# A change to a kernel

A Trainium2 kernel in Tile. Each change is traced through the code before it is run; then its result is given, and at the end why.

## The inputs

From the reference program:

~~~python
D_MODEL = 1024
BATCH = 1
SEQ = 1024
DEPTH = 2
D_MIX = D_MODEL
A_HEADS = 4
A_HEAD_DIM = 64
A_WIDTH = A_HEADS * A_HEAD_DIM
CHUNK = 128
B_HEADS = 8
B_HEAD_DIM = 64
B_WIDTH = B_HEADS * B_HEAD_DIM
DILATED_PAIRS = ((128, 1), (512, 4), (2048, 16))
ROT_DIM = B_HEAD_DIM // 4
ROPE_THETA = 500000.0
C_WIDTH = D_MIX - A_WIDTH - B_WIDTH
SSM_GROUP = 16
SSM_GROUPS = C_WIDTH // SSM_GROUP
SSM_STATE = 64
DT_MIN = 0.001
DT_MAX = 0.1
PROJ_WIDTH = 2 * A_WIDTH + 3 * B_WIDTH + C_WIDTH
N_EXPERTS = 16
N_EXPERT_GROUPS = 4
EXPERTS_PER_GROUP = N_EXPERTS // N_EXPERT_GROUPS
TOP_K = 2
D_EXPERT = D_MODEL // 2
MOE_BLOCK = 128
ALPHA = (2.0 * DEPTH) ** 0.25
BETA = (8.0 * DEPTH) ** -0.25
LN_EPS = 1e-5
NEG_INF = -1e30
kernel_name = 'hybrid_gmlp_dilated_s5_moe_deepnorm'
~~~

The reference program's inputs, by name, type and shape:

~~~text
x: float32 [1, 1024, 1024]
c: float32 [1, 1024]
positions: int32 [1, 1024]
ada_w: float32 [2, 1024, 6144]
ada_b: float32 [2, 6144]
w_in: float32 [2, 1024, 2304]
gm_ln_g: float32 [2, 256]
gm_ln_b: float32 [2, 256]
gm_ws: float32 [2, 4, 128, 128]
gm_bs: float32 [2, 4, 128]
ssm_lam_re: float32 [2, 16, 64]
ssm_lam_im: float32 [2, 16, 64]
ssm_log_dt: float32 [2, 16]
ssm_b_re: float32 [2, 16, 64, 16]
ssm_b_im: float32 [2, 16, 64, 16]
ssm_c_re: float32 [2, 16, 16, 64]
ssm_c_im: float32 [2, 16, 16, 64]
ssm_d: float32 [2, 16, 16]
glu_w: float32 [2, 256, 256]
glu_b: float32 [2, 256]
w_out: float32 [2, 1024, 1024]
ln1_g: float32 [2, 1024]
ln1_b: float32 [2, 1024]
router_w: float32 [1024, 16]
router_bias: float32 [16]
exp_w_gate: float32 [2, 16, 1024, 512]
exp_w_up: float32 [2, 16, 1024, 512]
exp_w_down: float32 [2, 16, 512, 1024]
ln2_g: float32 [2, 1024]
ln2_b: float32 [2, 1024]
~~~

## The kernel

This version passes the check below. Parts that the changes do not touch are left out, as marked.

~~~python
import math
from contextlib import ExitStack
import concourse.bass as bass
import concourse.tile as tile
from concourse import mybir
F32 = mybir.dt.float32
F32R = mybir.dt.float32r
I32 = mybir.dt.int32
AF = mybir.ActivationFunctionType
OP = mybir.AluOpType
AX = mybir.AxisListType
PSUM = bass.MemoryType.PSUM
DRAM = bass.MemoryType.DRAM
ET = mybir.EngineType
T, D, DEPTH = 1024, 1024, 2
NT = T // 128
GRP, CH, ST = 16, 16, 64
NE, FE = 16, 512
ALPHA = (2.0 * DEPTH) ** 0.25
# ... lines 20 to 49 left out
class Event:
    def __init__(self, at=None):
        self.at = at
# ... lines 53 to 63 left out
        f, fl, kind = getattr(self._e, name), self._fl, self._kind
# ... lines 65 to 68 left out
class Flow:
    def __init__(self):
        self.now, self.seq, self.idle = 0.0, 0, 0.0
        self.tasks, self.live, self.back, self.key = [], {}, {}, {}
        self.busy = {"act": 0.0, "dve": 0.0, "pool": 0.0, "sp": 0.0, "dma": 0.0}
        self.ready, self.last, self.loose = {}, {}, set()
        self.most, self.has, self.of = {}, {}, {}
# ... lines 76 to 122 left out
    def dma(self, q, out, in_, ins=()):
        t = max(self.busy[q], self._start(q, [in_, *ins], [out]))
        self.busy[q] = t = t + {"sp": 0.06, "act": 0.06, "pool": 1.05}[q]
        n = min(x.shape[0] * _free(x) for x in (out, in_))
        self.busy["dma"] = t = max(self.busy["dma"], t + 0.6) + n * 4 / 345e3
        self._done("dma", [in_, *ins], [out], t + 1.6)
        return t + 1.8
    def pe(self, us, out, ins, first=True):
        t = max(self.now, self._start("pe", ins, [out] if first else []))
        self.idle += t - self.now
        self.now = t = t + us
        self._done("pe", ins, [out], t)
    def on(self, *xs):
        return ("until", max(self.ready[x.tensor.name][0] + 0.2 for x in xs))
    def spawn(self, gen, prio=0):
        t = {"g": gen, "p": prio, "n": self.seq, "at": 0.0, "need": None, "send": None, "done": Event()}
        self.seq += 1
        self.tasks.append(t)
        self.tasks.sort(key=lambda t: (t["p"], t["n"]))
        return t["done"]
    def free(self, *tiles):
        for t in tiles:
            n = t.tensor.name
            k = self.key.pop(n)
            g = self.of.pop(n, None)
            if g:
                self.has[g] -= 1
            self.live[k] -= 1
            self.back.setdefault(k, []).append(self.last.get(n, 0.0))
    def _slots(self, t):
        out = []
        for pl in t["need"][1]:
# ... lines 155 to 158 left out
            out += [(x, i, pl) for i, x in enumerate(sorted(b))]
# ... lines 160 to 171 left out
    def _grant(self, t):
        _, _, shape, dt, m = t["need"]
        got = []
        for at, i, pl in self._slots(t)[:m or 1]:
            pool, tag, bufs = pl[:3]
# ... lines 177 to 180 left out
            tl = pool.tile(shape, dt, name=tag, tag=tag, bufs=bufs)
# ... lines 182 to 190 left out
    def run(self, until):
        while any(e.at is None for e in until):
            soon = None
            for t in self.tasks:
# ... lines 195 to 197 left out
                if w <= self.now:
# ... lines 199 to 201 left out
            else:
# ... lines 203 to 205 left out
                self.idle += soon - self.now
                self.now = soon
                continue
            self._step(t)
    def _step(self, t):
# ... lines 211 to 216 left out
        except StopIteration:
            t["done"].at = self.now
# ... lines 219 to 221 left out
        t["at"] = self.now
        if r[0] == "until":
            t["at"] = max(self.now, r[1])
        elif r[0] != "go":
            t["need"] = r
RAWS, UNITS, CHUNK = 2, 6, 1024
class Unit:
    def __init__(self, src, pools, n=512, after=None):
        self.src, self.pools, self.n, self.after = src, pools, n, after
        self.loaded, self.ready, self.hold, self.scale = Event(), Event(), None, None
    def part(self, w, k):
        return self.tile[:, w, k * self.n:(k + 1) * self.n]
class Trunk:
    def __init__(self, ctx, tc, I, out):
        self.tc, self.nc, self.I, self.out = tc, tc.nc, I, out
        fl = self.fl = Flow()
        self.free = fl.free
        self.v, self.a, self.g = (Eng(fl, e, k) for e, k in (
            (tc.nc.vector, "dve"), (tc.nc.scalar, "act"), (tc.nc.gpsimd, "pool")))
        self.cp = ctx.enter_context(tc.tile_pool(name="consts", bufs=1))
        self.wp = ctx.enter_context(tc.tile_pool(name="w", bufs=1))
        self.ps = ctx.enter_context(tc.tile_pool(name="ps", bufs=1, space=PSUM))
        self.dp = ctx.enter_context(tc.tile_pool(name="dram", bufs=1, space=DRAM))
        self.queue = []
    def pool(self, stack, name, side=None):
        kw = {"side": side} if side else {}
        return stack.enter_context(self.tc.tile_pool(name=name, bufs=1, **kw))
    def bank(self, kinds="B", m=None):
        n = {"A": 3, "B": 2, "Y": 2, "C": 1}
        return ("tile", [(self.ps, "bank" + k, n[k]) for k in kinds], [128, 512], F32, m)
    def tile(self, pool, shape, dt, tag, bufs, m=None):
        return ("tile", [(pool, tag, bufs)], shape, dt, m)
    def dma(self, out, in_, q="sp"):
        {"sp": self.nc.sync, "act": self.nc.scalar, "pool": self.nc.gpsimd}[q].dma_start(out, in_)
        return self.fl.dma(q, out, in_)
# ... lines 257 to 264 left out
    def to_row(self, dst, at, pool, tag):
        t = pool.tile([128, dst.shape[1]], F32, name=tag, tag=tag)
        self.v.tensor_scalar(t, at, 0.0, self.rc["rest"], op0=OP.is_equal, op1=OP.mult)
        self.v.scalar_tensor_tensor(dst, at, -1.0, t, op0=OP.add, op1=OP.add)
    def bcast_load(self, dst, row, q="sp"):
        return self.dma(dst, bass.AP(tensor=row.tensor, offset=row.offset,
                                     ap=[[0, dst.shape[0]], [1, dst.shape[-1]]]), q)
    def calm(self):
        return ("until", self.fl.busy["dve"] - self.slack)
    def split(self, hi, lo, src):
        self.a.activation(hi, src, AF.Copy)
        return self.v.tensor_sub(lo, src, hi.bitcast(F32)) + 0.2
# ... lines 277 to 283 stand in the diff
        v.tensor_scalar(a, var, f ** -2, EPS * f ** -2, op0=OP.mult, op1=OP.add)
        v.tensor_scalar(g, a.bitcast(I32), -0.5, 1595932665.0 - 2.0 ** 31, op0=OP.mult, op1=OP.add)
        z = g.bitcast(F32)
        if n == 1:
            v.tensor_scalar(t, a, z, z, op0=OP.mult, op1=OP.mult)
        else:
            v.tensor_mul(t, a, z)
            v.tensor_mul(t, t, z)
        v.scalar_tensor_tensor(y, t, -k, z, op0=OP.add, op1=OP.mult)
        if n == 1:
            v.tensor_scalar(t, a, y, y, op0=OP.mult, op1=OP.mult)
        else:
            v.tensor_mul(t, a, y)
            v.tensor_mul(t, t, y)
        v.scalar_tensor_tensor(t, t, b, t, op0=OP.add, op1=OP.mult)
        v.scalar_tensor_tensor(y, t, e, y, op0=OP.add, op1=OP.mult)
# ... lines 300 to 309 stand in the diff
                self.a.activation(junk, x, AF.Square, bias=s[:, 1:2], scale=1.0 / 32, accum_out=mv[:, j, 1:2])
                continue
            st = tp.tile([128, nb, 6], F32, name="bn_s", tag="bn_s", bufs=3)
            for k in range(nb):
                self.v.bn_stats(st[:, k], x[:, k * (width // nb):(k + 1) * (width // nb)])
            self.v.bn_aggr(mv[:, j], st.rearrange("p a b -> p (a b)"))
        rs = self.rstd(tp, mv[:, :, 1], n)
        return [(mv[:, j, 0:1], rs[:, j:j + 1]) for j in range(n)]
    def affine(self, dst, x, st, scale, shift, tmp):
        self.v.scalar_tensor_tensor(tmp, x, st[0], scale, op0=OP.subtract, op1=OP.mult)
        self.v.scalar_tensor_tensor(dst, tmp, st[1], shift, op0=OP.mult, op1=OP.add)
    def mm(self, out, l, r, start, stop, us=None, **kw):
        self.nc.tensor.matmul(out, l, r, start=start, stop=stop, **kw)
        n = _free(r)
        if us is None:
            us = n * (1 if l.dtype == F32R and n >= 256 else 4) / 2400
        self.fl.pe(us + 0.003, out, [l, r], start)
    def mm3(self, out, xh, xl, wh, wl, start, stop):
        self.mm(out, xh, wh, start, False)
        self.mm(out, xh, wl, False, False)
        self.mm(out, xl, wh, False, stop)
# ... lines 331 to 334 left out
    def tr4(self, pb, xs):
        for k, x in enumerate(xs):
            self.tr(pb[:, k * 128:k * 128 + 128], x)
# ... lines 338 to 340 left out
    def consts(self):
# ... lines 342 to 347 left out
        J = cp.tile([128, 128], I32, name="J")
# ... lines 349 to 353 left out
        self.ones = cp.tile([128, 128], F32, name="ones")
        v.memset(self.ones, 1.0)
# ... lines 356 to 358 left out
    def masks(self, tp):
        v = self.v
        mk = lambda s, dt=F32: tp.tile([128, 9], dt, name="mk_" + s)
        Di, b, Df, m, t, M = mk("i", I32), mk("b", I32), mk("f"), mk("m"), mk("t"), mk("M")
# ... lines 363 to 371 left out
        v.tensor_scalar(M, m, 0.0, NEG, op0=OP.is_equal, op1=OP.mult)
        v.tensor_scalar(t, m, 2.0, math.log(2.0), op0=OP.is_equal, op1=OP.mult)
        v.tensor_add(M, M, t)
        v.tensor_scalar(t, m, 3.0, math.log(3.0), op0=OP.is_equal, op1=OP.mult)
        v.tensor_add(M, M, t)
        yield self.fl.on(M)
        self.dma(self.dist.rearrange("(p c) -> p c", c=9), M, "act")
    def spread_masks(self, tp):
        R = tp.tile([128, T], F32, name="mk_R")
        self.dma(R, bass.AP(tensor=self.dist.tensor, offset=self.dist.offset, ap=[[1, 128], [1, T]]), "act")
        Xi, X = tp.tile([128, 128], I32, name="mk_xi"), tp.tile([128, 128], F32, name="mk_x")
# ... lines 383 to 385 left out
        for h in range(2):
            pb = yield self.bank()
            self.mm(pb, X, R[:, h * 512:h * 512 + 512], True, True)
            self.a.activation(self.mask[:, h * 4:h * 4 + 4].rearrange("p a b -> p (a b)"), pb, AF.Copy)
            self.free(pb)
    def sincos(self, tp, th, n):
        v = self.v
        mk = lambda s: tp.tile([128, n], F32, name="sc_" + s)
        k, r, s2, s, c, q, a, t = (mk(x) for x in ("k", "r", "z", "s", "c", "q", "a", "t"))
# ... lines 395 to 410 left out
        v.tensor_mul(s2, r, r)
# ... lines 412 to 417 left out
        def poly(dst, cs):
            v.tensor_scalar(dst, s2, cs[-1], None, op0=OP.mult)
            for p in reversed(cs[1:-1]):
                v.scalar_tensor_tensor(dst, dst, p, s2, op0=OP.add, op1=OP.mult)
# ... lines 422 to 435 left out
    def exp(self, tp, x, n, tag):
        v = self.v
        mk = lambda s: tp.tile([128, n], F32, name=f"ex_{s}{tag}")
# ... lines 439 to 452 left out
        b = tp.tile([128, n], I32, name=f"ex_b{tag}")
# ... lines 454 to 467 left out
    def param_loads(self, tp):
        I = self.I
# ... lines 470 to 485 left out
        pb = yield self.bank()
# ... lines 487 to 492 left out
        mk = lambda s: tp.tile([128, 16], F32, name=s)
# ... lines 494 to 563 left out
    def ssm_loads(self, l, tp):
        I = self.I
# ... lines 566 to 574 left out
    def ssm_setup(self, l, tp, B, Cn, Ds):
# ... lines 576 to 578 left out
        pb = yield self.bank()
        for c in range(2):
            self.tr(pb[:, c * 128:c * 128 + 128], Cn[:, c].rearrange("p a b -> p (a b)"))
        C = tl("C", [128, 2, 8, 16])
# ... lines 583 to 594 left out
    def ssm_quarter(self, l, q, tp, Bb, C, Ds):
        v, S = self.v, self.ssm[l][q]
        tl = lambda s, sh: self.tile(tp, sh, F32, "s_" + s, 1)
        g2 = slice(q * 2, q * 2 + 2)
        G = slice(l * 8 + q * 2, l * 8 + q * 2 + 2)
# ... lines 600 to 615 left out
        at = [self.dma(S[:, 3].rearrange("p (c k n) -> p c k n", c=2, k=2),
                       CA[:, :, :, 1:9].rearrange("p a b c d -> p a b (c d)"))]
# ... lines 618 to 642 left out
        pb = yield self.bank()
# ... lines 644 to 648 left out
        sh = [128, 2, 8, 16]
        ub = [self.turn[1][:, c, :, G].rearrange("p k g -> p g k")[:, :, :, None].to_broadcast(sh) for c in range(2)]
        lb = [self.turn[0][:, c, :, G].rearrange("p k g -> p g k")[:, :, None, :].to_broadcast(sh) for c in range(2)]
# ... lines 652 to 659 left out
        I, n = self.I, 2048
# ... lines 661 to 674 left out
        pb = yield self.bank("AY", 4)
# ... lines 676 to 691 left out
        pb = yield self.bank("AY", 4)
# ... lines 693 to 711 left out
        I, cp = self.I, self.cp
# ... lines 713 to 751 left out
        self.ada_ready[l][n].at = t
    def mod(self, tp, l, i, tag):
        t = tp.tile([128, D], F32, name="mod", tag=tag, bufs=1)
        ev = Event()
        def g():
            for n in (2 * i, 2 * i + 1):
                yield ("wait", self.ada_ready[l][n])
# ... lines 759 to 804 left out
    def enter(self, l, tiles, tp, bc):
# ... lines 806 to 810 left out
        if l:
            hs = yield self.tile(tp, [128, D], F32, "t", 2, n)
            junk = hs[-1]
            st = self.stats(tp, xs, D, junk if n > 1 else None)
            for k in ("lg", "lb"):
                yield ("wait", bc[k][1])
# ... lines 817 to 824 left out
        st = self.stats(tp, xs, D, junk if n > 1 else None)
        for k in ("sc", "sh"):
            yield ("wait", bc[k][1])
# ... lines 828 to 859 left out
    def gmlp_setup(self, l, tp):
        I, v = self.I, self.v
        g = self.gm = {}
        mk = lambda s, sh: tp.tile(sh, F32, name="gm_" + s, tag="gm_" + s)
        wt, bs, lg, lb = (mk(*a) for a in (("wt", [128, 4, 128]), ("bs", [128, 4]), ("lg", [128, 256]), ("lb", [128, 256])))
# ... lines 865 to 871 left out
        pb = yield self.bank()
# ... lines 873 to 876 left out
        self.pa_open.at = self.fl.now
    def gmlp(self, l, i, pb):
        yield ("wait", self.pa_open)
        v, g, tp = self.v, self.gm, self.pa
# ... lines 881 to 899 left out
        at = yield self.tile(tp, [128, 2, 256], F32R, "at", 2)
# ... lines 901 to 912 left out
        t = yield self.tile(tp, [128, 256], F32, "st", 2)
# ... lines 914 to 943 left out
    def rotate(self, i, pb, scale, tp, dst=None):
        v = self.v
        q = yield self.tile(tp, [128, 512], F32, "q", 2)
        self.a.activation(q, pb, AF.Copy, scale=scale)
# ... lines 948 to 976 left out
    def s5_quarter(self, l, q, U, Y, sp, ends):
        v = self.v
        fl = lambda a: a.rearrange("p a b -> p (a b)")
        mk = lambda n, sh: self.tile(sp, sh, F32, n, 2)
        sq = [128, 2, 2, 128]
        yield ("wait", self.ssm_ready[l][q])
        M = yield ("tile", [(self.wp, "wu", UNITS)], [128, 4, 512], F32, None)
# ... lines 984 to 988 left out
        pb = yield self.bank("YA")
# ... lines 990 to 1022 left out
        pb = yield self.bank("YA", 2)
# ... lines 1024 to 1038 left out
    def s5(self, l, U, stack):
        I, v = self.I, self.v
        tp = self.pool(stack, "s5", "right")
# ... lines 1042 to 1053 left out
        for h in range(2):
            yT = U[:, h * 8:h * 8 + 8].rearrange("p g (j t) -> p (g j) t", t=8)
            yf.append(yT.rearrange("p j t -> p (j t)"))
            for q in range(2):
                pb = yield self.bank()
                self.tr4(pb, [Y[:, q * 4 + k, h * 128:h * 128 + 128] for k in range(4)])
                t = self.a.activation(yT[:, :, q * 4:q * 4 + 4].rearrange("p j t -> p t j"),
                                      pb.rearrange("p (t j) -> p t j", t=4), AF.Copy)
# ... lines 1062 to 1065 left out
        for m in range(2):
            for nn in range(2):
                w = slice(nn * 512, nn * 512 + 512)
                pb = yield self.bank("YA")
                for k in range(2):
                    self.mm(pb, gw[:, k, m * 128:m * 128 + 128], yf[k][:, w], k == 0, k == 1)
                sg = yield self.tile(sp, [128, 512], F32, "sg", 1)
                self.a.activation(sg, pb, AF.Sigmoid, bias=gb[:, m:m + 1])
# ... lines 1074 to 1083 left out
        self.c_ready.at = t
    def attend(self, l, i, pr, kT, vt, oT, tp):
        v, n, qt = self.v, i + 1, self.q[i]
        M = self.mask[:, 8 - n:].rearrange("p a b -> p (a b)")
        ch = [(c, min(4, n - c) * 128) for c in range(0, n, 4)]
        slot = yield ("tile", self.slots, [128, 4, 512], F32, None)
        P = self.loose(slot)
        self.late_left -= 1
        if self.late_left == 2:
            self.late.at = self.fl.now
        small = lambda s, k: tp.tile([128, k, 2], F32, name=s, tag=s, bufs=12)
        mx, sm = small("mx", 2), small("sm", 3)
        for j, (c, w) in enumerate(ch):
            pb = yield self.bank("AY", 2)
            for a in range(2):
                r = slice(a * 64, a * 64 + 64)
                self.mm(pb[a][:, :w], qt[r, pr], kT[r, pr, c * 128:c * 128 + w], True, True, w * 2 / 2400)
            for a in range(2):
                t = v.tensor_tensor_reduce(P[:, j * 2 + a, :w], pb[a][:, :w], M[:, c * 128:c * 128 + w], -1.0,
# ... lines 1103 to 1106 left out
        at = []
        for j, (c, w) in enumerate(ch):
            for a in range(2):
                p = P[:, j * 2 + a, :w]
                at.append(0.2 + self.a.activation(p, p, AF.Exp, bias=mx[:, len(ch) - 1, a:a + 1], scale=-1.0,
# ... lines 1112 to 1119 left out
        self.a.activation(rb, rs[:, :, None].to_broadcast([128, 2, 64]), AF.Copy)
        po, b = None, self.fl.busy
        for j, (c, w) in enumerate(ch):
            yield ("until", at[j * 2 + 1])
            PT = yield self.tile(tp, [128, 512], F32, "PT", 6, 2)
            for a in range(2):
                pt = PT[a]
                pb = yield self.bank()
                self.tr4(pb, [P[:, j * 2 + a, k * 128:k * 128 + 128] for k in range(w // 128)])
                if b["dve"] + 0.3 < b["act"]:
                    v.tensor_copy(pt[:, :w], pb[:, :w])
                else:
                    self.a.activation(pt[:, :w], pb[:, :w], AF.Copy)
# ... lines 1133 to 1136 left out
            if po is None:
                yield self.fl.on(rb)
                rt = yield self.tile(tp, [128, 128], F32, "rt", 2)
                pb = yield self.bank()
                self.mm(pb[:, 0:128], rb.rearrange("p a b -> p (a b)"), self.ident, True, True)
                self.a.activation(rt, pb[:, 0:128], AF.Copy)
                self.free(pb, rb)
            yield self.fl.on(*PT)
            if po is None:
                po = yield self.bank("CY")
            for k in range(w // 128):
                for a in range(2):
                    hd = pr * 2 + a
                    self.mm(po[a * 64:a * 64 + 64, 0:128], vt[:, c + k, hd * 64:hd * 64 + 64],
# ... lines 1151 to 1153 left out
        v.tensor_mul(oT[:, pr], po[:, 0:128], rt)
        self.free(po, rt)
# ... lines 1156 to 1165 left out
    def attention(self, l, kT, vt, tp):
        ends = []
        for i in range(NT):
            yield ("wait", self.q_ready[i])
            oT = yield self.tile(tp, [128, 4, 128], F32, "oT", 2)
            ends += [self.fl.spawn(self.attend(l, i, pr, kT, vt, oT, tp), 4) for pr in range(4)]
        for e in ends:
            yield ("wait", e)
    def route_consts(self, tp):
        nc, cp, v = self.nc, self.cp, self.v
        mk = lambda s, sh, dt=F32: cp.tile(sh, dt, name="rc_" + s)
        c = self.rc = {}
        it = tp.tile([128, 256], I32, name="rc_it")
        def iota(s, sh, pattern, base=0, mult=0):
            n = 1
            for d in sh[1:]:
                n *= d
            nc.gpsimd.iota(it[:, :n] if len(sh) == 2 else it[:, :n].rearrange("p (a b) -> p a b", a=sh[1]),
                           pattern=pattern, base=base, channel_multiplier=mult)
            t = c[s] = mk(s, sh)
            v.tensor_copy(t if len(sh) == 2 else t.rearrange("p a b -> p (a b)"), it[:, :n])
# ... lines 1187 to 1189 left out
        nc.gpsimd.iota(it.rearrange("p (a b) -> p a b", a=NE), pattern=[[1, NE], [-1, NE]], base=0, channel_multiplier=0)
        c["lt"] = mk("lt", [128, NE, NE], mybir.dt.bfloat16)
        v.tensor_scalar(c["lt"].rearrange("p a b -> p (a b)"), it, 0.0, TINY, op0=OP.is_le, op1=OP.mult)
        c["strict"] = mk("strict", [128, 128])
        v.tensor_sub(c["strict"], self.upper, self.ident)
        c["cb"] = mk("cb", [128, 2, 15])
        at = 1
        for p, n in enumerate(CAPS):
            v.memset(c["cb"][:, 1, p:p + 1], 128.0 * at)
# ... lines 1199 to 1205 stand in the diff
        for s in ("sc", "rank"):
            r[s] = mk(s, [128, NT, NE])
        r["e"] = mk("e", [128, NT, 2, NE])
        r["cnt"] = mk("cnt", [128, NE])
        r["wts"] = mk("wts", [128, NT, 2])
        r["idx"] = mk("idx", [128, NBLK], I32)
        r["i0"] = mk("i0", [128, 1])
        r["idx0"] = mk("idx0", [128, 1], I32)
        r["wsl"] = mk("wsl", [128, NBLK])
        r["ord"] = mk("ord", [128, 15], I32)
        r["ovx"] = mk("ovx", [128, NOVER], I32)
        r["nov"] = mk("nov", [128, 1], I32)
    def w_out(self, l):
# ... lines 1219 to 1221 left out
        for k, u in enumerate(units):
            u.scale = (gates[k // 4], k % 4 == 3)
        def load():
            for m, g in enumerate(gates):
                g.tile = yield self.tile(self.cp, [128, 512], F32, "ada_w", 3)
                yield ("wait", self.ada_ready[l][4 + m])
                c0 = 2 * D + m * 512
                g.ready.at = self.bcast_load(g.tile, self.modrow[l, c0:c0 + 512])
        self.fl.spawn(load(), 0)
        return units
    def mix(self, l, i, units, last):
        for e in (self.a_ready[i], self.b_ready[i], self.c_ready):
            yield ("wait", e)
        if i:
            yield ("wait", self.mp_open)
            x = yield self.tile(self.mp, [128, D], F32, "mx", 5)
        else:
            x = None
        m = yield ("tile", self.mslots, [128, 2, D], F32R, None)
# ... lines 1241 to 1248 left out
        self.fl.spawn(self.mix_main(l, i, units, m, x, last), 5)
    def mix_x(self, l, i, x):
        self.dma(x, self.I["x"][0, i * 128:i * 128 + 128] if l == 0 else self.xres[i * 128:i * 128 + 128])
    def mix_main(self, l, i, units, m, x, last):
        pb = []
        m4 = m.rearrange("p a (k t) -> p a k t", k=8)
        for hf in range(2):
            b = yield self.bank("A")
# ... lines 1257 to 1259 left out
                yield ("wait", u.ready)
                for k in range(2):
                    kk = kh * 2 + k
                    self.mm3(b, m4[:, 0, kk], m4[:, 1, kk], u.part(0, k), u.part(1, k), kk == 0, kk == 7)
                if last:
                    self.free(u.tile)
                if kh % 2:
                    yield ("go",)
        self.free(m)
# ... lines 1269 to 1274 stand in the diff
        tp, bc = self.mp, self.mbc
        if x is None:
            x = yield self.tile(tp, [128, D], F32, "mx", 5)
            self.mix_x(l, i, x)
        yield self.fl.on(x, *pb)
        for hf in range(2):
# ... lines 1281 to 1328 stand in the diff
        v.tensor_tensor(d, x[:, :, None, :].to_broadcast([128, n, m, m]), x[:, :, :, None].to_broadcast([128, n, m, m]),
                        op=OP.subtract)
        v.tensor_tensor(d, d, lt, op=OP.is_ge)
        v.tensor_reduce(r, d, AX.X, OP.add)
    def choose(self, j, tp):
        v, c, r = self.v, self.rc, self.rt
        mk = lambda s, *n: tp.tile([128, *n], F32, name="ch_" + s, tag="ch_" + s, bufs=1)
        sc, e12 = r["sc"][:, j:j + 4], r["e"][:, j:j + 4]
        if j == 0:
            v.memset(r["cnt"], 0.0)
        sel, ri, rg = mk("sel", 4, NE), mk("ri", 16, 4), mk("rg", 4, 4)
        row = lambda x: x[:, None, :].to_broadcast([128, 4, x.shape[1]])
        s4 = lambda x: x.rearrange("p t (g j) -> p (t g) j", g=4)
        v.tensor_add(sel, sc, row(c["rb"]))
# ... lines 1343 to 1349 left out
        gb = gm[:, :, None].to_broadcast([128, 16, 4])
        mem = mk("mem", 4, NE)
        v.scalar_tensor_tensor(s4(mem), ri, 2.0, gb, op0=OP.is_lt, op1=OP.mult)
        yield self.fl.on(mem)
        pr = yield self.bank()
        self.mm(pr[:, 0:64], c["strict"], mem.rearrange("p t e -> p (t e)"), True, True, 0.2)
        self.mm(pr[:, 64:128], self.ones, mem.rearrange("p t e -> p (t e)"), True, True, 0.2)
# ... lines 1357 to 1362 left out
        n, rank = mk("n", 4, NE), r["rank"][:, j:j + 4]
# ... lines 1364 to 1372 left out
        p0 = yield self.bank()
        for k in range(0, 4, 2):
            oh = tp.tile([128, 2, 128], F32, name="ch_oh", tag="ch_oh", bufs=2)
            v.tensor_tensor(oh, c["i128"][:, None, :].to_broadcast([128, 2, 128]),
                            z[:, k:k + 2, None].to_broadcast([128, 2, 128]), op=OP.is_equal)
            yield self.fl.on(oh)
            for q in range(2):
                self.mm(p0[:, 0:1], oh[:, q], c["tok"][:, j + k + q:j + k + q + 1], k + q == 0, k + q == 3, 0.11)
# ... lines 1381 to 1386 left out
        self.chosen[j // 4].at = self.fl.now
        w, d, x = r["wts"][:, j:j + 4], mk("dn", 4), mk("x", 4, 2, NE)
        v.tensor_mul(x, e12, sc[:, :, None, :].to_broadcast([128, 4, 2, NE]))
# ... lines 1390 to 1392 left out
        v.tensor_mul(w, w, d[:, :, None].to_broadcast([128, 4, 2]))
    def place(self, tp):
        v, c, r = self.v, self.rc, self.rt
        mk = lambda s, sh, dt=F32: tp.tile(sh, dt, name="pl_" + s, tag="pl_" + s)
        tmp = lambda sh: tp.tile(sh, F32, name="pl_tmp", tag="pl_tmp%d" % (math.prod(sh) > 128 * 256), bufs=1)
        cnt = r["cnt"]
        n = NE - 1
        pos = mk("pos", [128, 1, n])
        self.ranks(pos, cnt[:, None, 1:NE], tmp([128, 1, n, n]))
        pos = pos[:, 0]
        P, PT = mk("P", [128, n, n]), tmp([128, n, 2, n])
        v.tensor_tensor(P, pos[:, :, None].to_broadcast([128, n, n]),
                        c["i128"][:, None, 0:n].to_broadcast([128, n, n]), op=OP.is_equal)
        cb = mk("cb", [128, NE, 2])
        v.memset(cb[:, 0, 0:1], 128.0)
        v.memset(cb[:, 0, 1:2], 0.0)
        v.tensor_mul(PT, P[:, :, None, :].to_broadcast([128, n, 2, n]), c["cb"][:, None].to_broadcast([128, n, 2, n]))
        v.tensor_reduce(cb[:, 1:NE], PT, AX.X, OP.add)
        yield ("until", self.fl.busy["dve"] - 1.0)
        cap, base = cb[:, :, 0], cb[:, :, 1]
        ov, nb, ovo = mk("ov", [128, NE]), mk("nb", [128, NE]), mk("ovo", [128, NE])
        ovi = mk("ovi", [128, NE], I32)
# ... lines 1415 to 1420 left out
        big = tmp([128, NE, NE])
        v.scalar_tensor_tensor(big, c["lt"], 0.0, nb[:, None, :].to_broadcast([128, NE, NE]), op0=OP.is_equal, op1=OP.mult)
        v.tensor_reduce(ovo, big, AX.X, OP.add)
        d2 = mk("d2", [128, NE])
# ... lines 1425 to 1428 left out
        sl, s2 = mk("sl", [128, NT, NE]), mk("s2", [128, NT, NE])
        bc = lambda t: t[:, None, :].to_broadcast([128, NT, NE])
        v.tensor_tensor(sl, r["rank"], bc(cap), op=OP.is_ge)
        v.tensor_add(s2, r["rank"], bc(base))
        v.tensor_mul(sl, sl, bc(d2))
        v.tensor_add(sl, sl, s2)
        sf, x = mk("sf", [128, 2 * NT]), tmp([128, NT, 2, NE])
        v.tensor_mul(x, sl[:, :, None, :].to_broadcast([128, NT, 2, NE]), r["e"])
        v.tensor_reduce(sf, x.rearrange("p t k e -> p (t k) e"), AX.X, OP.add)
        yield ("until", self.fl.busy["dve"] - 1.0)
        bi, bf, wf = mk("bi", [128, 16], I32), mk("bf", [128, 16]), mk("wf", [128, 16])
# ... lines 1440 to 1445 left out
        v.tensor_mul(gt, P.rearrange("p e q -> p q e"), c["i128"][:, None, 1:NE].to_broadcast([128, n, n]))
        v.tensor_reduce(fo, gt, AX.X, OP.add)
        v.tensor_copy(r["ord"], fo)
        self.ord_ready.at = self.fl.on(r["ord"])[1]
        pb = yield self.bank("YC")
        for i in range(0, 16, 4):
            oh = yield self.tile(tp, [128, 4, 128], F32, "pl_oh", 1)
            ob = yield self.tile(tp, [128, 4, 2, NBLK], F32, "pl_ob", 2)
            four = lambda x, n: x[:, i:i + 4, None].to_broadcast([128, 4, n])
            tok = c["tok"][:, i // 2:i // 2 + 2, None, None].to_broadcast([128, 2, 2, NBLK])
            v.tensor_tensor(oh, c["i128"][:, None, :].to_broadcast([128, 4, 128]), four(wf, 128), op=OP.is_equal)
            v.tensor_tensor(ob[:, :, 1], c["i128"][:, None, :NBLK].to_broadcast([128, 4, NBLK]), four(bf, NBLK),
# ... lines 1458 to 1462 left out
            for k in range(4):
                self.mm(pb[:, :2 * NBLK], oh[:, k], ob[:, k].rearrange("p a b -> p (a b)"),
                        i + k == 0, i + k == 15, 0.13)
            self.free(oh, ob)
        at = mk("at", [128, NBLK])
        v.tensor_copy(at, pb[:, :NBLK])
        self.to_row(r["idx"], at, tp, "pl_t")
        self.idx_ready.at = self.fl.on(r["idx"])[1]
        v.tensor_copy(r["wsl"], pb[:, NBLK:2 * NBLK])
        self.wsl_ready.at = self.fl.on(r["wsl"])[1]
        self.free(pb)
        ic, b3, of = mk("ic", [128, NE]), tmp([128, NOVER, NE]), mk("of", [128, NOVER])
# ... lines 1475 to 1513 left out
        ev.tile = xT
        ev.at = self.fl.on(xT)[1]
    def block(self, l, b, units, xe, last, tp):
# ... lines 1517 to 1519 left out
        pb = []
# ... lines 1521 to 1546 left out
        hT = yield self.tile(tp, [128, 2, 4, 128], F32R, "hT", 2)
# ... lines 1548 to 1571 left out
    def over(self, l, n):
        nc, v, tc, I, r = self.nc, self.nc.vector, self.tc, self.I, self.rt
        with ExitStack() as stk:
            tp = self.pool(stk, "over", "right")
            mk = lambda s, sh, dt=F32, b=1: tp.tile(sh, dt, name="ov_" + s, tag="ov_" + s, bufs=b)
            with tc.For_i(0, n, 1) as i:
# ... lines 1578 to 1590 left out
                bank = lambda: self.ps.tile([128, 512], F32, name="bankB", tag="bankB", bufs=2)
                def tr4(pb, xs):
                    for k, x in enumerate(xs):
                        nc.tensor.transpose(pb[:, k * 128:k * 128 + 128], x, self.ident)
# ... lines 1595 to 1615 left out
                hT = mk("hT", [128, 4, 128])
# ... lines 1617 to 1630 left out
                nc.gpsimd.indirect_dma_start(out=self.xa[l][:, :], in_=y, in_offset=None, compute_op=OP.add,
                                             out_offset=bass.IndirectOffsetOnAxis(ap=ix, axis=0))
    def leave(self, l, tiles, tp, bc):
        xs = yield self.tile(tp, [128, D], F32, "x", NT, len(tiles))
        for i, x in zip(tiles, xs):
            self.dma(x, self.xa[l][i * 128:i * 128 + 128])
        yield self.fl.on(*xs)
        st = self.stats(tp, xs, D, tp.tile([128, D], F32, name="junk", tag="junk", bufs=1) if len(xs) > 1 else None)
        for i, x, t in zip(tiles, xs, st):
            self.affine(x, x, t, bc["lg"][0], bc["lb"][0], x)
# ... lines 1641 to 1643 left out
    def prep(self, st, tp, loads, sets):
        yield from self.masks(tp)
        yield from self.ssm_params(tp, *loads)
        st.close()
        with ExitStack() as st:
            yield from self.spread_masks(self.pool(st, "mk", "right"))
        with ExitStack() as st:
            rp = self.pool(st, "rc", "right")
# ... lines 1652 to 1659 left out
        with ExitStack() as st:
            yield from self.ssm_setup(0, self.pool(st, "setup", "right"), *sets)
        with ExitStack() as st:
            z = self.pool(st, "zero", "right").tile([128, D], F32, name="zero")
            self.g.memset(z, 0.0)
            yield self.fl.on(z)
            for t in (*self.xa, *self.h2):
                self.dma(t[T:T + 128], z)
        self.slack = 0.0
    def emit(self):
        fl, dp = self.fl, self.dp
        self.modrow = dp.tile([DEPTH, 6 * D], F32, name="modrow")
        two = lambda n, sh: [dp.tile(sh, F32, name=f"{n}{l}") for l in range(DEPTH)]
        self.sd = two("sd", [T, 256])
        self.mixT = [dp.tile([2, D, T], F32, name=f"mixT{l}") for l in range(DEPTH)]
        self.xa, self.h2 = two("xa", [T + 128, D]), two("h2", [T + 128, D])
        self.xres = dp.tile([T, D], F32, name="xres")
        self.dist = dp.tile([128 * 9], F32, name="dist")
        self.ssm = [[dp.tile([128, 4, 512], F32, name=f"ssm{l}{q}") for q in range(4)] for l in range(DEPTH)]
        self.ssm_ready = [[Event() for q in range(4)] for l in range(DEPTH)]
        self.ada_ready = [[Event() for n in range(12)] for l in range(DEPTH)]
        self.wpools, self.raws = [(self.wp, "wu", UNITS)], [(self.wp, "raw", RAWS)]
        fl.most = {"w": 6, "x": 2, "m": 1}
# ... lines 1683 to 1689 left out
    def front(self, l):
        I = self.I
# ... lines 1692 to 1694 left out
        self.bc = bc = {}
        if l:
            bc["lg"], bc["lb"] = self.row(ln, I["ln2_g"][l - 1], "lg"), self.row(ln, I["ln2_b"][l - 1], "lb")
            bc["sc"], bc["sh"] = self.mod(ln, l, 1, "sc"), self.mod(ln, l, 0, "sh")
        else:
            bc["sc"], bc["sh"] = ((ln.tile([128, D], F32, name=n), Event()) for n in ("sc", "sh"))
    def layer(self, l):
        fl, dp, I = self.fl, self.dp, self.I
        ev = lambda n=NT: [Event() for _ in range(n)]
        self.a_ready, self.b_ready, self.q_ready, self.k_ready = ev(), ev(), ev(), ev()
        self.hT_ready, self.s_ready, self.mix_done, self.chosen = ev(), ev(), ev(), ev(2)
        self.c_ready, self.b_left, self.left, self.late_left = Event(), [4] * NT, [4, 4], 4 * NT
        self.pa_open, self.kq_open, self.at_open, self.s5_go = ev(4)
        self.hT, self.q = [None] * NT, [None] * NT
        ra, lu, lk, pa_s, kq_s, at_s = (ExitStack() for _ in range(6))
        self.slots = [(self.pool(ra, "hT", "right"), "hT", NT)]
        self.wslots, self.xslots, self.mslots = ([(*self.slots[0], g)] for g in ("w", "x", "m"))
        ln, bc = self.ln, self.bc
        if l == 0:
            st, sb = ExitStack(), ExitStack()
            sets = self.ssm_loads(0, self.pool(sb, "ssm_in", "right"))
            tp = self.pool(st, "prm", "right")
            loads = self.param_loads(tp)
        ins = [fl.spawn(self.enter(l, t, ln, bc), 2 if t[0] > 1 else -2) for t in ((0,), (1,), (2, 3), (4, 5), (6, 7))]
        uv, us, ua = self.w_first
        uk, uq = self.w_in(l, 1024), self.w_in(l, 512)
        if l == 0:
            fl.spawn(self.ada_first(), -1)
            self.weights([u for us in self.w_first for u in us] + uk + uq)
            fl.spawn(self.ada([(0, n) for n in range(4, 12)], self.hT_ready[1]), 4)
            prep = fl.spawn(self.prep(st, tp, loads, sets), 4)
        else:
            fl.spawn(self.ada([(1, n) for n in range(6, 10)], Event(0.0)), 4)
# ... lines 1728 to 1731 left out
        task = lambda to, f, *a: to.append(fl.spawn(f(*a), 3))
# ... lines 1733 to 1744 left out
        m1 = fl.spawn(first(), 5)
        m2 = fl.spawn(second(), 5)
        mk = fl.spawn(keys(), 5)
        mq = fl.spawn(queries(), 5)
        def left():
# ... lines 1750 to 1755 left out
            self.kq_open.at = fl.now
# ... lines 1757 to 1760 left out
        fl.spawn(self.gmlp_setup(l, pa), 1)
        fl.spawn(left(), 0)
        if l == 0:
            fl.run([prep])
            sb.close()
        U = self.loose(self.pool(lu, "U", "right").tile([128, 16, 128], F32, name="U"))
        with ExitStack() as st:
            fl.run([fl.spawn(self.s_turn(l, U, self.pool(st, "S0", "right")), 1)])
        fl.run([fl.spawn(self.s5(l, U, lk), 3)])
        lk.close()
        lu.close()
# ... lines 1772 to 1778 stand in the diff
        self.weights(uo)
        def out():
            for i in range(NT):
                yield from self.mix(l, i, uo, i == NT - 1)
        fl.spawn(out(), 2)
        fl.run([self.kq_open])
        fl.run([fl.spawn(self.attention(l, self.kT, self.vt, self.att), 2), mq])
        fl.run(qk)
        fl.run(self.b_ready)
# ... lines 1788 to 1790 left out
        mx_s = ExitStack()
        mp = self.mp = self.pool(mx_s, "mix", "right")
        self.mp_open.at = fl.now
        bc = self.mbc = {k: (mp.tile([128, D], F32, name=k), Event()) for k in ("lg", "lb", "sc", "sh")}
        def rows():
            for k, r in (("lg", I["ln1_g"][l]), ("lb", I["ln1_b"][l])):
                bc[k][1].at = self.bcast_load(bc[k][0], r)
            for k, i in (("sc", 4), ("sh", 3)):
                for n in (2 * i, 2 * i + 1):
# ... lines 1800 to 1805 stand in the diff
        for u in ue[0][2:]:
            u.hold = self.normed
        for us in ue[1:]:
            for u in us:
                u.hold = self.idx_ready
        self.weights([u for p in order for u in ue[p + 1]])
        fl.run(self.chosen)
        fl.run(self.mix_done)
        mx_s.close()
        if l:
            self.wpools.append((self.pool(lk, "wx", "left"), "wu", 1))
        with ExitStack() as st:
            tp = self.pool(st, "exp", "right")
# ... lines 1819 to 1821 left out
            e = fl.spawn(self.place(self.pool(pl_s, "place", "right")), 0)
            self.idx0_ready.at = fl.on(self.rt["idx0"])[1]
            ends = []
            for p in order:
                n, b = (1, 0) if p < 0 else (CAPS[p], 1 + sum(CAPS[:p]))
                for k in range(n):
                    xe = Event()
                    fl.spawn(self.gather(l, b + k, xe, tp), 3 if b + k else -1)
                    ends.append(fl.spawn(self.block(l, b + k, ue[p + 1], xe, k == n - 1, tp), 5))
            fl.run([e])
            pl_s.close()
            nov = self.nc.values_load(self.rt["nov"][0:1, 0:1], min_val=0, max_val=NOVER)
            if l == 0:
                tp1 = self.pool(pl_s, "setup1", "right")
                ends.append(fl.spawn(self.ssm_setup(1, tp1, *self.ssm_loads(1, tp1)), 4))
# ... lines 1837 to 1849 left out
        else:
            with ExitStack() as st:
                ln = self.pool(st, "ln", "left")
                bc = {"lg": self.row(ln, I["ln2_g"][l], "lg"), "lb": self.row(ln, I["ln2_b"][l], "lb")}
                self.over(l, nov)
                fl.run([fl.spawn(self.leave(l, t, ln, bc), 2) for t in ((0,), (1,), (2, 3), (4, 5), (6,), (7,))])
_INS = ["x", "c", "positions", "ada_w", "ada_b", "w_in", "gm_ln_g", "gm_ln_b", "gm_ws", "gm_bs",
        "ssm_lam_re", "ssm_lam_im", "ssm_log_dt", "ssm_b_re", "ssm_b_im", "ssm_c_re", "ssm_c_im",
        "ssm_d", "glu_w", "glu_b", "w_out", "ln1_g", "ln1_b", "router_w", "router_bias",
        "exp_w_gate", "exp_w_up", "exp_w_down", "ln2_g", "ln2_b"]
def kernel(**inputs):
# ... lines 1861 to 1864 left out
    arrays, I = {}, {}
    for name in _INS:
        a = np.ascontiguousarray(inputs[name])
        arrays[f"in_{name}_dram"] = a
        I[name] = nc.dram_tensor(f"in_{name}_dram", a.shape, mybir.dt.from_np(a.dtype), kind="ExternalInput").ap()
    out = nc.dram_tensor("out_0_dram", (1, T, D), F32, kind="ExternalOutput").ap()
# ... lines 1871 to 1876 left out
~~~

## The check

Each version is built for the chip and then run in the instruction-level simulator with its race detector on. The run must end, and the outputs must be finite and agree with the reference within bounds. A version can fail by a data race, a semaphore race, a deadlock, NaN or inf, wrong values, a read of memory that it has not written, or a refusal by the build. The simulator fills memory that was never written with NaN and refuses most reads of bytes that still belong to an earlier tile. Tile gives a tile its slot at its first write; tiles of one tag take their slots in the order in which the code first writes them, while other ready work may be reordered; a deadlock over slots is found when the kernel is built. The race detector takes semaphore waits and drains, with what follows from them, as order. Queue order serves between TensorE's matmuls and transposes, except in the row-tile case below; on another engine it does not order a compute instruction's write after an earlier compute instruction's read, whatever the distance. It also counts as data races, when nothing orders them, two engines on one PSUM bank and 32-partition quadrant, reads included; two matmuls from different row tiles of one tiling mode into one bank and quadrant; and two Pool instructions in which different Q7 cores both read or both write the same 16 partitions, the cores being counted from each operand's start partition. A wait on an engine's compute instruction covers its earlier compute instructions. Most reads of SBUF or PSUM bytes last written under another tensor's name are refused, padding included.

## Change 1, to the kernel above

~~~diff
--- before.py
+++ after.py
@@ -277,7 +277,7 @@
     def rstd(self, tp, var, n=1):
         v = self.v
         mk = lambda s, dt=F32, b=2: tp.tile([128, n], dt, name="rs_" + s, tag=f"rs_{s}{n}", bufs=b)
-        a, g, t, y = mk("a"), mk("g", I32), mk("t"), mk("y", F32, 3)
+        a, g, t, y = mk("a"), mk("g", I32), mk("t"), mk("y", F32, 8)
         c2, k = 0.703952253, 2.38924456
         b, e = -1.25 / 0.375 / c2 ** 2, 1.875 / 0.375 / c2 ** 4
         f = 0.375 * c2 ** 5
@@ -300,10 +300,10 @@
         return y
     def stats(self, tp, xs, width, junk=None):
         n, nb = len(xs), max(1, width // 512)
-        mv = tp.tile([128, n, 2], F32, name="bn_m", tag=f"bn_m{n}", bufs=3)
+        mv = tp.tile([128, n, 2], F32, name="bn_m", tag=f"bn_m{n}", bufs=8)
         for j, x in enumerate(xs):
             if junk is not None and (j or n == 1):
-                s = tp.tile([128, 2], F32, name="bn_a", tag="bn_a", bufs=2)
+                s = tp.tile([128, 2], F32, name="bn_a", tag="bn_a", bufs=4)
                 self.a.activation(junk, x, AF.Copy, accum_out=s[:, 0:1])
                 self.a.activation(s[:, 1:2], s[:, 0:1], AF.Copy, scale=-1.0 / (32 * D))
                 self.a.activation(mv[:, j, 0:1], s[:, 0:1], AF.Copy, scale=1.0 / D)
@@ -1199,7 +1199,7 @@
             at += n
             v.memset(c["cb"][:, 0, p:p + 1], 128.0 * n)
         c["rw"] = mk("rw", [128, 8, NE])
-        self.dma(c["rw"], self.I["router_w"].rearrange("(k p) e -> p k e", p=128))
+        self.dma(c["rw"], self.I["router_w"].rearrange("(p k) e -> p k e", k=8))
         c["rb"] = mk("rb", [128, NE])
         self.bcast_load(c["rb"], self.I["router_bias"])
         r = self.rt = {}
@@ -1269,6 +1269,42 @@
         if last:
             self.mixed.at = self.fl.now
         self.fl.spawn(self.mix_tail(l, i, pb, x, last), 2)
+    def router_setup(self, l, tp):
+        v, I = self.v, self.I
+        C, M = tp.tile([128, 4, 8], F32, name="rw_c"), tp.tile([128, 8, 4, NE], F32, name="rw_m")
+        S = self.rsum = tp.tile([128, 4, NE], F32, name="rw_s")
+        col = lambda x: x.rearrange("(p k) -> p k", k=8)
+        for n in range(6, 10):
+            yield ("wait", self.ada_ready[l][n])
+        for q, x in enumerate((I["ln1_g"][l], I["ln1_b"][l], self.modrow[l, 4 * D:5 * D], self.modrow[l, 3 * D:4 * D])):
+            self.dma(C[:, q], col(x))
+        yield self.fl.on(C)
+        v.tensor_mul(C[:, 0:2], C[:, 0:2], C[:, 2:3].to_broadcast([128, 2, 8]))
+        v.tensor_mul(M, self.rc["rw"][:, :, None, :].to_broadcast([128, 8, 4, NE]),
+                     C.rearrange("p q k -> p k q")[:, :, :, None].to_broadcast([128, 8, 4, NE]))
+        yield self.fl.on(M)
+        pb = yield self.bank("YC")
+        for k in range(8):
+            self.mm(pb[:, 0:4 * NE], self.ones, M[:, k].rearrange("p q e -> p (q e)"), k == 0, k == 7, 0.2)
+        self.a.activation(S.rearrange("p q e -> p (q e)"), pb[:, 0:4 * NE], AF.Copy)
+        self.free(pb)
+        self.rw = M[:, :, 0]
+        self.rw_ready.at = self.fl.on(S)[1]
+    def logits(self, x, ev, tp):
+        yield ("wait", self.rw_ready)
+        xv = x.rearrange("p (f k) -> p k f", k=8)
+        p = yield self.bank("YC")
+        for q in range(2):
+            hT = yield self.tile(tp, [128, 512], F32, "mhT", 2)
+            pb = yield self.bank()
+            self.tr4(pb, [xv[:, q * 4 + k] for k in range(4)])
+            self.a.activation(hT, pb, AF.Copy)
+            self.free(pb)
+            yield self.fl.on(hT)
+            for k in range(4):
+                self.mm(p[:, 0:NE], hT[:, k * 128:k * 128 + 128], self.rw[:, q * 4 + k], q + k == 0, q + k == 4, 0.2)
+            self.free(hT)
+        ev.bank, ev.at = p, self.fl.now
     def mix_tail(self, l, i, pb, x, last):
         v = self.v
         yield ("wait", self.mp_open)
@@ -1281,48 +1317,44 @@
             w = slice(hf * 512, hf * 512 + 512)
             v.scalar_tensor_tensor(x[:, w], x[:, w], ALPHA, pb[hf], op0=OP.mult, op1=OP.add)
         self.free(*pb)
+        ev = Event()
+        self.fl.spawn(self.logits(x, ev, tp), 2)
         yield ("wait", bc["lg"][1])
         yield ("wait", bc["lb"][1])
+        xa = yield self.tile(tp, [128, D], F32, "mxa", 2)
         yield self.fl.on(x)
-        self.affine(x, x, self.stats(tp, [x], D)[0], bc["lg"][0], bc["lb"][0], x)
-        yield self.fl.on(x)
-        xa = yield self.tile(tp, [128, D], F32, "mxa", 2)
+        s1 = self.stats(tp, [x], D)[0]
+        self.affine(xa, x, s1, bc["lg"][0], bc["lb"][0], xa)
+        yield self.fl.on(xa)
+        yield ("wait", ev)
         if last:
-            st = self.stats(tp, [x], D)
-            self.a.activation(xa, x, AF.Copy, scale=ALPHA)
+            s2 = self.stats(tp, [xa], D)[0]
         else:
-            st = self.stats(tp, [x], D, xa)
-            self.a.activation(xa, x, AF.Copy, scale=ALPHA)
-            yield self.fl.on(st[0][1])
+            s2 = self.stats(tp, [xa], D, x)[0]
+            yield self.fl.on(s2[1])
+        S, t = self.rsum, tp.tile([128, NE], F32, name="mlg", tag="mlg", bufs=3)
+        v.scalar_tensor_tensor(t, S[:, 0], s1[0], ev.bank[:, 0:NE], op0=OP.mult, op1=OP.subtract)
+        self.free(ev.bank)
+        v.scalar_tensor_tensor(t, t, s1[1], S[:, 1], op0=OP.mult, op1=OP.subtract)
+        v.scalar_tensor_tensor(t, S[:, 2], s2[0], t, op0=OP.mult, op1=OP.add)
+        v.scalar_tensor_tensor(t, t, s2[1], S[:, 3], op0=OP.mult, op1=OP.subtract)
+        self.a.activation(self.rt["sc"][:, i], t, AF.Sigmoid, scale=-1.0)
         yield ("wait", bc["sc"][1])
         yield ("wait", bc["sh"][1])
-        self.affine(x, x, st[0], bc["sc"][0], bc["sh"][0], x)
+        self.affine(x, xa, s2, bc["sc"][0], bc["sh"][0], x)
         if last:
             self.normed.at = self.fl.on(x)[1]
+        self.a.activation(xa, xa, AF.Copy, scale=ALPHA)
         yield self.fl.on(xa)
         self.dma(self.xa[l][i * 128:i * 128 + 128], xa)
         self.free(xa)
-        yield self.fl.on(x)
-        self.h2_at = self.dma(self.h2[l][i * 128:i * 128 + 128], x)
-        p = yield self.bank("YC")
-        for q in range(2):
-            hT = yield self.tile(tp, [128, 512], F32, "mhT", 2)
-            pb = yield self.bank()
-            self.tr4(pb, [x[:, (q * 4 + k) * 128:(q * 4 + k + 1) * 128] for k in range(4)])
-            self.a.activation(hT, pb, AF.Copy)
-            self.free(pb)
-            yield self.fl.on(hT)
-            for k in range(4):
-                self.mm(p[:, 0:NE], hT[:, k * 128:k * 128 + 128], self.rc["rw"][:, q * 4 + k],
-                        q + k == 0, q + k == 4, 0.2)
-            self.free(hT)
-        self.free(x)
-        self.a.activation(self.rt["sc"][:, i], p[:, 0:NE], AF.Sigmoid)
-        self.free(p)
-        self.mix_done[i].at = self.fl.now
         self.left[i // 4] -= 1
         if not self.left[i // 4]:
             self.fl.spawn(self.choose(i // 4 * 4, tp), 1)
+        yield self.fl.on(x)
+        self.h2_at = self.dma(self.h2[l][i * 128:i * 128 + 128], x)
+        self.free(x)
+        self.mix_done[i].at = self.fl.now
     def ranks(self, r, x, d):
         v, (n, m) = self.v, x.shape[1:]
         lt = self.rc["lt"][:, :m, :m][:, None].to_broadcast([128, n, m, m])
@@ -1772,7 +1804,7 @@
         self.att = self.pool(at_s, "att", "right")
         self.at_open.at = fl.now
         uo = self.w_out(l)
-        self.mp_open, self.late, self.normed, self.mixed = ev(4)
+        self.mp_open, self.late, self.normed, self.mixed, self.rw_ready = ev(5)
         fl.spawn(self.ada([(1, n) for n in (range(6) if l == 0 else (10, 11))], self.mixed), 4)
         for u in uo[4:]:
             u.after = self.late
@@ -1800,6 +1832,7 @@
                     yield ("wait", self.ada_ready[l][n])
                 bc[k][1].at = self.bcast_load(bc[k][0], self.modrow[l, i * D:(i + 1) * D])
         fl.spawn(rows(), 4)
+        fl.spawn(self.router_setup(l, mp), 2)
         self.ord_ready, self.idx_ready, self.idx0_ready, self.wsl_ready = ev(4)
         ue = [self.expert_units(l, p) for p in range(-1, 15)]
         order = [-1] + ORDER
~~~

### Trace

1. The hunks, in order.
- `rstd`: tag `rs_y{n}` goes from 3 to 8 bufs.
- `stats`: `bn_m{n}` 3 to 8 bufs, `bn_a` 2 to 4.
- `c["rw"]` load: feature index becomes `p*8+k`; shape stays [128, 8, 16].
- New `router_setup`: tiles `rw_c`, `rw_m`, `rw_s` in `mp`, four DMAs, one bank of "YC", event `rw_ready`.
- New `logits`: transposes of strided views of `x`, tag `mhT`, banks "B" and "YC".
- `mix_tail`: first norm writes `xa`, `x` serves as junk, logits are rebuilt in `mlg` from `ev.bank` and `S`, `choose` is spawned before the `h2` store.
- `layer`: event `rw_ready`, spawn of `router_setup`.

2. Algebra. With x raw, xa = (x−m1)·r1·g + b and h = (xa−m2)·r2·sc + sh. C rows are g, b, sc (`modrow` 4D:5D, as `("sc", 4)`) and sh (3D:4D, as `("sh", 3)`). `tensor_mul(C[:, 0:2], ...)` gives g·sc and b·sc. S0..S3 are sums over all features of g·sc·W, b·sc·W, sc·W, sh·W; `ones` sums over p and the eight matmuls over k. L = x·(g·sc·W). The four ops give t1 = S0·m1 − L; t2 = r1·t1 − S1 = −(xa·sc·W); t3 = S2·m2 + t2; t4 = r2·t3 − S3 = −logit. `scale=-1.0` restores the sign. `affine` multiplies by `scale` directly, and both paths take the same `modrow` columns, so the two forms agree.

3. Layouts. `xv[:, k]` holds feature f·8+k at column f; transposed, partition f holds feature f·8+k. `self.rw[:, k]` holds feature p·8+k at partition p, and `col` uses the same split. For q=1, k=3: `xv[:, 7]` meets `self.rw[:, 7]`. They match. The only printed reader of `rc["rw"]` is now `router_setup`.

4. Operands. `xv[:, k]` is an fp32 SBUF operand with element step 8 inside the partition, ending at element 127·8+7 = 1023. `self.rw[:, k]` is 16 contiguous floats at offset 64k of M. The product into M uses 3 free dims; `C.rearrange("p q k -> p k q")` leaves dim 0 alone. The first `mlg` op has one PSUM tensor input, `ev.bank`, within the limit of one that the Trainium skill's "PSUM — Partial Sum Buffer" sets. `col(x)` DMAs move 8 contiguous floats per partition. Output 4·16 = 64 columns fits a bank.

5. Flags in `logits`. Start `q + k == 0` holds only at (0,0). Stop `q + k == 4` holds only at (1,3), since q=0 reaches 3. One group of eight, alone in bank `p`. In `router_setup`, start at k=0 and stop at k=7.

6. Who writes before each read? `C` gets four DMAs, one per q, after waits on `ada_ready[l][6..9]`, the chunks covering columns 3072 to 5119. `M` and `S` are written whole. `self.rsum` is read after `yield ("wait", ev)`, and `ev.at` is set only at the end of `logits`, which begins with the wait on `rw_ready`. So `S` and `self.rw` belong to the current layer when traced. `ev.bank` is set on the same line as `ev.at`.

7. Is `x` overwritten before the transposes read it? `self.stats(tp, [xa], D, x)` writes `x` as junk on ScalarE, and the second `affine` writes it on VectorE. Both are traced after `yield ("wait", ev)`, hence after both `tr4` calls. Tile records the write after those reads and places the semaphore. The transposes are traced after the residual add, as the spawn follows it. `activation(xa, xa, scale=ALPHA)` is traced after the `affine` that reads `xa`, so `h` uses the unscaled value and the store gets ALPHA·xa. `xa` and `x` are freed after their DMAs.

8. Slot cycles on tags outside the flow's accounting: `bn_m1`, `rs_y1` (8), `bn_a` (4), `mlg` (3). Each tail now holds s1 across yields until the `mlg` ops and takes two tiles of `bn_m1` and of `rs_y1`. A tail cannot call `stats` before it has `mxa`, which has 2 slots and is freed after the last use of s1 and s2. At most two tails hold statistics. For a later tile to need tail A's s1 slot early, at least eight later allocations must come before A's `mlg` ops, with all eight slots held at once. A's own s2 is one; seven more need four other tails to pass through the second `mxa` slot while A waits on `ev`. Tasks sort by `(t["p"], t["n"])`, so A's `logits` is served ahead of later ones; that overtaking does not arise. s2's last reader is the second `affine`, behind waits on `sc` and `sh` that hold both tails alike. `mlg` is written and read with no yield between.

9. Bank cycle. "YC" has 3 banks. `logits(i)` keeps one until tail i frees `ev.bank`, and tail i needs `mxa` first. Can banks be held by tails without `mxa` while both `mxa` holders have no bank? Tail i spawns `logits(i)` and requests `mxa` after the `lg`/`lb` waits, so both queues are in tile order. Before `rw_ready` no `logits` takes a bank, since the wait precedes the request, and `router_setup` gets its bank. At release, tiles 0, 1, 2 take the three banks; 0 and 1 hold `mxa`, finish, and free both. In a middle trip, holders i and i+1 are the oldest, so their `logits` were served first. For tile 7 no competitor remains. `choose` takes `self.bank()`, kind B, freed without `mxa`. The bodies of `_grant` and `run` are partly left out.

10. Does `rw_ready` depend on tails? For l=0 chunks 4 to 11 are spawned on `hT_ready[1]`; for l=1 chunks 6 to 9 on `Event(0.0)`. `rows()` waits on the same chunks. Neither needs a tail.

11. Earlier `choose`. It reads `r["sc"][:, j:j+4]`; each tail decrements `left` after tracing its sigmoid, so all four are traced. `h2` gathers are spawned after `fl.run(self.mix_done)`, and `mix_done[i]` is still set after the `h2` DMA. The removed block's waits on `x`, `hT` reappear in `logits`. `mx_s.close()` follows `mix_done`, after every reader of M and S.

12. Space in `mp`, per partition: C 128 B, M 8·4·16·4 = 2048 B, S 256 B, `mlg` 3·64 B, statistics a few hundred bytes. About 3 KiB; the total cannot be formed from the printed lines.

13. Numerics. S0·m1 − L subtracts a mean term from an fp32 sum; rounding is of fp32 order. A near tie in routing could flip, possible but unlikely.

14. Weighing. No fault is certain. Possible ones, in order of meeting: a space refusal at build from 3 KiB more, then a routing flip. The riskiest new access is the junk write into `x` while TensorE transposes it; `yield ("wait", ev)` closes it. The version should pass.

Verdict before the run: it passes the check (chance of passing: 77 in 100).

### Result

The version passed the check.

## Why change 1 passed

A near version deadlocked:

~~~text
DeadlockException: Deadlock detected!
Tile bn_m_5637 (needed by I-5641, InstActivation from kernel.py::66) is waiting for a slot of tag 'bn_m1' of pool 'mix' (bufs=3); all of that tag's slots are held by bn_m_5523, bn_m_5542, bn_m_5602.
If the tiles on a line above must be live at the same time, raise bufs= for their tag or give some of them another tag.
  line 1904, in kernel: with tile.TileContext(nc) as tc, ExitStack() as ctx:
~~~

From that version to this one:

~~~diff
--- before.py
+++ after.py
@@ -278,5 +278,5 @@
         v = self.v
         mk = lambda s, dt=F32, b=2: tp.tile([128, n], dt, name="rs_" + s, tag=f"rs_{s}{n}", bufs=b)
-        a, g, t, y = mk("a"), mk("g", I32), mk("t"), mk("y", F32, 3)
+        a, g, t, y = mk("a"), mk("g", I32), mk("t"), mk("y", F32, 8)
         c2, k = 0.703952253, 2.38924456
         b, e = -1.25 / 0.375 / c2 ** 2, 1.875 / 0.375 / c2 ** 4
@@ -301,8 +301,8 @@
     def stats(self, tp, xs, width, junk=None):
         n, nb = len(xs), max(1, width // 512)
-        mv = tp.tile([128, n, 2], F32, name="bn_m", tag=f"bn_m{n}", bufs=3)
+        mv = tp.tile([128, n, 2], F32, name="bn_m", tag=f"bn_m{n}", bufs=8)
         for j, x in enumerate(xs):
             if junk is not None and (j or n == 1):
-                s = tp.tile([128, 2], F32, name="bn_a", tag="bn_a", bufs=2)
+                s = tp.tile([128, 2], F32, name="bn_a", tag="bn_a", bufs=4)
                 self.a.activation(junk, x, AF.Copy, accum_out=s[:, 0:1])
                 self.a.activation(s[:, 1:2], s[:, 0:1], AF.Copy, scale=-1.0 / (32 * D))
~~~

The weakest place is the tag `bn_m1` in pool `mix`. The change stretches the life of `s1`: it is written at `s1 = self.stats(tp, [x], D)[0]` and its `bn_m1` tile is last read by the first `mlg` op, after `yield ("wait", ev)` and after `s2` is taken from the same tag. One tail thus holds two tiles at once, and `mxa` (2 slots) lets two tails reach `stats`: four tiles.

The rule comes from the message: tiles of a tag that must be live together need as many `bufs`. With `bufs=3`, `bn_m_5637` waited while three tiles held the tag. Its first writer is an `InstActivation`, which fits `activation(mv[:, j, 0:1], ...)` on the junk path, so it is the `s2` of a tail. The holders are likely two `s1` tiles and one `s2`, with the freeing `mlg` op traced after the fourth tile's write; the message does not name the tails. The build gave no program.

`bufs=8` in `stats` covers the four. `rs_y1` lives as long through `s1[1]`, which the second `mlg` op reads, and also goes to 8; `bn_a` goes from 2 to 4. No run shown raises one of the three alone. In the earlier kernel `affine(x, x, self.stats(...)[0], ...)` read the first statistics with no yield between, so each tail held one tile.

The pass settles nothing about the chip.

The trace in hindsight. Step 8 decided it: two tails bounded by `mxa`, two statistic tiles each, four against 8 slots. One sentence of step 11 is false: only the wait on `hT` reappears in `logits`; the `yield self.fl.on(x)` before the `h2` store stays in `mix_tail`, and `logits` has no such wait on `x`. It did not matter, since Tile orders the transposes after the residual add. Step 8's exclusion of overtaking and step 9's bank order rested on the partly left-out `_grant`, `_slots` and `run`; step 10 rested on the left-out `ada`. Step 14 named the junk write into `x` as riskiest, while the near run points to `bn_m1`. The result settles the space doubt of step 12, the bank cycle of step 9 and, for these inputs in the simulator, the routing flip of step 13.

To carry over. When a change moves the last read of a tagged tile past a yield or past another allocation of the same tag, count the tiles each task holds at once times the tasks that can interleave there, and compare the product with `bufs`.
